# A change to a kernel

A Trainium2 kernel in Tile. Each change is traced through the code before it is run; then its result is given, and at the end why.

## The inputs

From the reference program:

~~~python
D_MODEL = 1024
BATCH = 1
SEQ = 512
DEPTH = 2
N_MIXERS = 2
RMS_EPS = 1e-6
GM_CHUNK = 128
GM_WIDTH = 2 * D_MODEL
GM_GROUPS = 8
GM_GROUP_DIM = GM_WIDTH // GM_GROUPS
RET_QK_DIM = 256
RET_HEADS = D_MODEL // RET_QK_DIM
RET_V_DIM = 2 * D_MODEL // RET_HEADS
RET_CHUNK = 128
ROPE_BASE = 10000.0
D_FF = 4 * D_MODEL
N_A = (DEPTH + 1) // 2
N_B = DEPTH // 2
kernel_name = "hybrid_gmlp_retention_trunk"
_drawn_inputs = setup_inputs
def setup_inputs(seed: int = 0) -> dict:
    key = jax.random.key(seed)
    ks = jax.random.split(key, 16)
    f32 = jnp.float32
    nrm = lambda k, shape, scale: jax.random.normal(k, shape, f32) * scale
    return {
        "x": nrm(ks[0], (BATCH, SEQ, D_MODEL), 1.0),
        "norm_mix_g": 1.0 + nrm(ks[1], (DEPTH, D_MODEL), 0.02),
        "norm_ffn_g": 1.0 + nrm(ks[2], (DEPTH, D_MODEL), 0.02),
        "a_w_in": nrm(ks[3], (N_A, D_MODEL, 2 * GM_WIDTH), D_MODEL ** -0.5),
        "a_b_in": nrm(ks[4], (N_A, 2 * GM_WIDTH), 0.02),
        "a_v_norm_g": 1.0 + nrm(ks[5], (N_A, GM_WIDTH), 0.02),
        "a_w_s": nrm(ks[6], (N_A, GM_GROUPS, GM_CHUNK, GM_CHUNK), GM_CHUNK ** -0.5),
        "a_b_s": 1.0 + nrm(ks[7], (N_A, GM_GROUPS, GM_CHUNK), 0.02),
        "a_w_out": nrm(ks[8], (N_A, GM_WIDTH, D_MODEL), GM_WIDTH ** -0.5),
        "b_w_in": nrm(ks[9], (N_B, D_MODEL, 2 * RET_HEADS * (RET_QK_DIM + RET_V_DIM)), D_MODEL ** -0.5),
        "b_head_norm_g": 1.0 + nrm(ks[10], (N_B, RET_HEADS * RET_V_DIM), 0.02),
        "b_w_out": nrm(ks[11], (N_B, RET_HEADS * RET_V_DIM, D_MODEL), (RET_HEADS * RET_V_DIM) ** -0.5),
        "mlp_w1": nrm(ks[12], (DEPTH, D_MODEL, D_FF), D_MODEL ** -0.5),
        "mlp_w2": nrm(ks[13], (DEPTH, D_FF, D_MODEL), D_FF ** -0.5),
        "final_norm_g": 1.0 + nrm(ks[14], (D_MODEL,), 0.02),
    }
def setup_inputs(seed=0):
    import zlib
    import numpy as np
    out = dict(_drawn_inputs(seed))
    spreads = {}
    factors = {'a_b_in': 2.947,
     'a_v_norm_g': 16.573,
     'a_b_s': 18.127,
     'b_head_norm_g': 147.601,
     'final_norm_g': 23.462,
     'norm_ffn_g': 4.578}
    for name, (base, spread) in spreads.items():
        noise = np.random.default_rng([zlib.crc32(name.encode()), seed]).standard_normal(out[name].shape)
        drawn = base * np.exp(spread * noise) if base else spread * noise
        out[name] = __import__('jax').numpy.asarray(drawn.astype(out[name].dtype))
    for name, factor in factors.items():
        out[name] = (out[name] * factor).astype(out[name].dtype)
    return out
~~~

## The kernel

This version passes the check below. Parts that the changes do not touch are left out, as marked.

~~~python
from contextlib import ExitStack
import numpy as np
import concourse.bass as bass
import concourse.tile as tile
from concourse import mybir
from concourse.masks import make_identity
from concourse._compat import with_exitstack
F32 = mybir.dt.float32
F32R = mybir.dt.float32r
I32 = mybir.dt.int32
AF = mybir.ActivationFunctionType
ALU = mybir.AluOpType
PSUM = bass.MemoryType.PSUM
P = 128
T = 512
D = 1024
KD = D // P
# ... lines 18 to 20 left out
H = 4
DK = 256
DV = 512
# ... lines 24 to 27 left out
        self.adds, self.over, self.next, self.slot, self.split, self.uses = adds, over, None, None, 0, 0
# ... lines 29 to 34 left out
    def __init__(self, raw, view, shape, raws=(), make=None, over=None):
# ... lines 36 to 38 left out
def pieces_f(w, rows, cols):
    out = []
    for c in range(cols[0], cols[1], 256):
        raw = Raw(w[rows[0] : rows[1], c : c + 256].rearrange("(k p) n -> p k n", p=P))
        for i in range(2):
            out.append(Piece(raw, (slice(None), slice(None), slice(i * P, (i + 1) * P)), [P, 8, P]))
    return out
def pieces_t(w, rows, cols, parts=1):
    out = []
    for r in range(rows[0], rows[1], 512):
        raw = Raw(w[r : r + 512, cols[0] : cols[1]].rearrange("(k p) n -> p k n", p=P), parts)
        for i in range(2):
            out.append(Piece(raw, (slice(None), slice(2 * i, 2 * i + 2), slice(None)), [P, 2, 512]))
    return out
def pieces_o(w, rows, cols):
    out = []
    for c in range(cols[0], cols[1], 512):
        raw = Raw(w[rows[0] : rows[1], c : c + 512].rearrange("(k p) n -> p k n", p=P))
        for i in range(2):
            out.append(Piece(raw, (slice(None), slice(None), slice(i * 256, (i + 1) * 256)), [P, 4, 256]))
    return out
@with_exitstack
def trunk(ctx, tc, x, norm_mix_g, norm_ffn_g, a_w_in, a_b_in, a_v_norm_g, a_w_s, a_b_s, a_w_out,
          b_w_in, b_head_norm_g, b_w_out, mlp_w1, mlp_w2, final_norm_g, trig, decay, out):
    nc = tc.nc
    ctx.enter_context(tc.manual_schedule())
    keep = ctx.enter_context(tc.tile_pool(name="keep", bufs=1))
    wts = ctx.enter_context(tc.tile_pool(name="wts", bufs=3))
    bigp = ctx.enter_context(tc.tile_pool(name="bigp", bufs=17))
    work = ctx.enter_context(tc.tile_pool(name="work", bufs=2))
    psum = ctx.enter_context(tc.tile_pool(name="psum", bufs=6, space=PSUM))
# ... lines 70 to 73 left out
    def tmp(name, tag, bufs=2):
        return work.tile([P, T], F32, tag=tag, name=name, bufs=bufs)
    def zt(name):
        return tmp(name, "z", 4)
    def acc(name):
        return psum.tile([P, 512], F32, tag="acc", name=name, bufs=6)
    def mis(name):
        return psum.tile([P, 512], F32, tag="mis", name=name, bufs=2)
    def f32(ap):
        return ap.bitcast(F32)
# ... lines 84 to 88 left out
    wide = keep.tile([P, D], F32, name="wide")
    rbc, r2bc = wide[:, 0:T], wide[:, T:D]
# ... lines 91 to 100 left out
    xT2 = [big([P, 4, T], F32, f"xT{b}") for b in range(2)]
    xT = [xT2[k // 4][:, k % 4, :] for k in range(KD)]
    hH, hL = [None] * KD, [None] * KD
# ... lines 104 to 117 left out
    nc.scalar.copy(out=onesr, in_=rows)
    MIX, FFN, VG, HG, BU = 0, 16, 32, 48, 64
# ... lines 120 to 127 left out
    def place(r):
        a, shape, name = raws.index(r), [P] + list(r.src.shape[1:]), f"raw{raws.index(r)}"
# ... lines 130 to 132 left out
        if used.count("own") < 2:
            r.slot = "own"
            return wts.tile(shape, F32, tag="raw", name=name, bufs=2)
# ... lines 136 to 140 left out
    def load_raws():
        while pos["raw"] < len(raws):
# ... lines 143 to 152 left out
            while r.done < r.parts:
                load_part(r)
            if hold is not None:
                hold.append(r)
# ... lines 157 to 164 left out
        held, hold = hold, None
        for r in held:
            add_up(r)
    def prep_tiles(i):
        p = order[i]
        p.hi = wts.tile(p.shape, F32R, tag="wH", name=f"wH{i}", bufs=4)
        p.lo = wts.tile(p.shape, F32R, tag="wL", name=f"wL{i}", bufs=3)
    def prep(upto, low=None):
        low = upto if low is None else low
        while pos["piece"] < min(upto, len(order)):
# ... lines 175 to 177 left out
            while any(raws.index(r) >= pos["raw"] for r in p.raws):
# ... lines 179 to 183 left out
            nc.scalar.copy(out=p.hi, in_=p.src)
            pos["piece"] += 1
        lower(low)
    def lower(low):
        while pos["low"] < min(low, len(order)):
# ... lines 189 to 194 left out
    def launch(g):
        if next(g, "end") != "end":
            pending.append(g)
    def advance():
        for g in list(pending):
            if next(g, "end") == "end":
                pending.remove(g)
    def flush():
        while pending:
# ... lines 204 to 207 left out
    def step(fn, *ps):
        for p in ps:
            order.append(p)
            for r in p.raws:
                if r not in raws:
                    r.extra = may["extra"]
                    raws.append(r)
            for r in p.raws:
                r.uses += 1
        steps.append((fn, ps))
    def do(fn):
        step(lambda: fn())
    def mm3(ps, ah, al, bh, bl, start, stop, resumed=False):
# ... lines 221 to 226 left out
    def fresh_h(k):
        if k % 4 == 0:
            for h, n in ((hH, "hH"), (hL, "hL")):
                t = big([P, 4, T], F32R, f"{n}{k}")
                h[k : k + 4] = [t[:, i, :] for i in range(4)]
    def norm_split(k, gcol):
        fresh_h(k)
        g = gT[:, gcol + k : gcol + k + 1]
        nc.vector.tensor_scalar_mul(hH[k], xT[k], g)
        nc.vector.scalar_tensor_tensor(out=hL[k], in0=xT[k], scalar=g, in1=f32(hH[k]), op0=ALU.mult, op1=ALU.subtract)
    def squares(k, gcol):
        if k == 0:
            state["ssq"] = tmp(f"ssq{gcol}", "ssq", 1)
            nc.scalar.activation(state["ssq"], xT[k], AF.Square)
        else:
            sq = tmp(f"sq{gcol}_{k}", "sq")
            nc.scalar.activation(sq, xT[k], AF.Square)
# ... lines 244 to 251 left out
    def split(src, name, low=nc.vector):
        tag = "uz" if src.shape[1] == T else "small"
        hi, lo = [work.tile(list(src.shape), F32R, tag=tag, name=f"{name}_{i}", bufs=2) for i in range(2)]
        nc.scalar.copy(out=hi, in_=src)
        low.tensor_tensor(out=lo, in0=src, in1=f32(hi), op=ALU.subtract)
        return hi, lo
    def stats(ssq, dst, scale, name, power=mhalf):
        hi, lo = split(ssq, f"st_{name}", nc.gpsimd)
        yield
        ps = mis(f"st_{name}")
        nc.tensor.matmul(ps, lhsT=onesr, rhs=hi, start=True, stop=False)
        nc.tensor.matmul(ps, lhsT=onesr, rhs=lo, start=False, stop=True)
        own = tmp(f"own_{name}", "uz")
        a = work.tile([P, NT], F32, tag="ms", name=f"ms_{name}", bufs=2)
        nc.vector.tensor_tensor(out=by_token(own), in0=by_token(ps), in1=diag_mask, op=ALU.mult)
        nc.vector.tensor_reduce(out=a, in_=by_token(own), op=ALU.add, axis=mybir.AxisListType.X)
        nc.vector.tensor_scalar(out=a, in0=a, scalar1=scale, scalar2=EPS, op0=ALU.mult, op1=ALU.add)
        nc.gpsimd.tensor_tensor(out=dst, in0=a, in1=power[:, 0:NT], op=ALU.pow)
        yield
    def by_half(v):
        return v.rearrange("p (n j) -> p n j", j=64)
    def wide_stats(ssq, dst, scale, name):
        hi, lo = split(ssq, f"st_{name}", nc.gpsimd)
        yield
        ps = mis(f"st_{name}")
        nc.tensor.matmul(ps, lhsT=onesr, rhs=hi, start=True, stop=False)
        nc.tensor.matmul(ps, lhsT=onesr, rhs=lo, start=False, stop=True)
        own = tmp(f"own_{name}", "uz")
        a, r = [work.tile([P, 8], F32, tag=t, name=f"{t}_{name}", bufs=1) for t in ("wa", "wr")]
        mask = two.unsqueeze(1).broadcast_to([P, 8, 64])
        nc.vector.tensor_tensor(out=by_half(own), in0=by_half(ps), in1=mask, op=ALU.mult)
        nc.vector.tensor_reduce(out=a, in_=by_half(own), op=ALU.add, axis=mybir.AxisListType.X)
        nc.vector.tensor_scalar(out=a, in0=a, scalar1=scale, scalar2=EPS, op0=ALU.mult, op1=ALU.add)
        rsqrt(r, a, 8)
        yield
        part = work.tile([P, 8], F32R, tag="wp", name=f"wp_{name}", bufs=1)
        nc.scalar.copy(out=part, in_=r)
        nc.vector.tensor_sub(out=part[64:P, :], in0=r[64:P, :], in1=f32(part[64:P, :]))
        dg = work.tile([P, T], F32R, tag="uz", name=f"dg_{name}", bufs=2)
        nc.vector.tensor_tensor(out=by_half(dg), in0=mask, in1=f32(part).unsqueeze(2).broadcast_to([P, 8, 64]), op=ALU.mult)
        yield
        ps = mis(f"bc_{name}")
        nc.tensor.matmul(ps, lhsT=onesr, rhs=dg, start=True, stop=True)
        nc.scalar.copy(out=dst, in_=ps)
    def spread(src, dst, name):
        d = []
        for part in split(src, f"sp_{name}"):
            dg = work.tile([P, T], F32R, tag="uz", name=f"dg{len(d)}_{name}", bufs=2)
            nc.vector.tensor_tensor(out=by_token(dg), in0=diag_mask, in1=over_tokens(f32(part)), op=ALU.mult)
            d.append(dg)
        yield
        ps = mis(f"bc_{name}")
        nc.tensor.matmul(ps, lhsT=onesr, rhs=d[0], start=True, stop=False)
        nc.tensor.matmul(ps, lhsT=onesr, rhs=d[1], start=False, stop=True)
        nc.scalar.copy(out=dst, in_=ps)
    def norm(name):
        yield from stats(state["ssq"], r4, 1.0 / D, name)
        yield from spread(r4, rbc, name)
    def norm_squares(name):
        yield from stats(state["ssq"], r2s[:, 0, :], 1.0 / D, name, mone)
        nc.vector.tensor_scalar(out=r2s[:, 1, :], in0=r2s[:, 0, :], scalar1=-1.0, scalar2=0.0, op0=ALU.mult, op1=ALU.add)
    def mm_f(p, ps, bH, bL, ks, last):
        for k in ks:
            mm3(ps, p.hi[:, k, :], p.lo[:, k, :], bH[k], bL[k], k == 0, k == last)
    def mm_o(p, t, ps, bH, bL):
        ts = slice(t * P, (t + 1) * P)
        for k in range(4):
            mm3(ps, p.hi[:, k, ts], p.lo[:, k, ts], bH[:, k, :], bL[:, k, :], k == 0, k == 3)
    def feat(p, bufs, evac, name, behind=None, bank=acc, first=False):
        def run(p):
            ps = bank(name)
            mm_f(p, ps, *bufs(), range(8), 7)
            advance()
            refill()
            if first:
                launch(evac(ps))
            if behind:
                behind()
# ... lines 330 to 340 stand in the diff
            refill()
            if behind:
                behind()
            launch(evacs[0](pa))
            launch(evacs[1](pb))
        step(run, p, q)
    def tokens(plist, bufs, evac, name, behind=None, last=None, banks=(acc,) * 4):
        accs = {}
        behind = behind or {}
        def one(i):
            def run(p):
                if i == 0:
                    for n in range(NT):
                        accs[n] = banks[n](f"{name}_{n}")
                aH, aL = bufs()
                for n in range(NT):
                    s = slice(n * P, (n + 1) * P)
                    for k in range(2):
                        kk = 2 * i + k
                        mm3(accs[n], aH[kk][:, s], aL[kk][:, s], p.hi[:, k, :], p.lo[:, k, :], kk == 0, kk == 7)
                advance()
                refill()
                if i in behind:
                    behind[i]()
                if i == 3:
                    for n in range(NT):
                        launch(evac(n, accs[n]))
            return run
        for i, p in enumerate(plist[:2] if last else plist):
            step(one(i), p)
        if last:
            step(lambda *ps: last(bufs, accs, evac, *ps), *plist[2:])
    def hs():
        return hH, hL
    fresh = set()
    def seven(w, row, col, a, dst, name, plan=range(7), behind={}, after={}, last=None, apart=False, scaled=False, swap=False):
        def part(i, j):
            r, c = row + 512 * i, col + 512 * (1 - j if swap else j)
# ... lines 379 to 384 left out
        parts, banks = {}, {}
        BANK = "acbacda" if apart else "acbacaa"
        FIRST = (0, 1, 2, 5) if apart else (0, 1, 2)
        OUT = [[((0, 0), ALU.add)], [((1, 1), ALU.add)], [((0, 0), ALU.add)], [((0, 1), ALU.subtract)], [((0, 1), ALU.add)],
               [((1, 1), ALU.subtract)], [((1, 0), ALU.add)]]
        if apart:
            OUT[3].append(((1, 1), ALU.subtract))
            OUT[5].append(((1, 0), ALU.add))
        def add_to(m, n, t, op, bank):
            m, n = 2 * m + t, 1 - n if swap else n
            v, sign = dst[n][:, m, :], op == ALU.subtract
# ... lines 396 to 398 left out
            elif scaled:
                nc.vector.scalar_tensor_tensor(out=v, in0=bank, scalar=r2s[:, int(sign), m : m + 1], in1=v, op0=ALU.mult, op1=ALU.add)
            else:
                nc.vector.tensor_tensor(out=v, in0=v, in1=bank, op=op)
        def one(s, i):
            then = dict(zip(plan, plan[1:])).get(s)
            def run(p):
                bk = BANK[s]
                if i == 0 and s in FIRST:
                    banks[bk] = [acc(f"sm{name}{bk}{t}") for t in range(2)]
                for t in range(2):
                    for k in range(2):
                        kk = 2 * i + k
                        mm3(banks[bk][t], *parts[s](kk, t), p.hi[:, k, :], p.lo[:, k, :], s in FIRST and kk == 0, kk == 3, True)
                advance()
                refill()
                if i == 0 and then is not None:
                    form(then)
                if (s, i) in behind:
                    behind[s, i]()
                if i == 1:
                    for (m, n), op in OUT[s]:
                        for t in range(2):
                            add_to(m, n, t, op, banks[bk][t])
                        fresh.discard((1 - n if swap else n, m))
                    if s in after:
                        after[s]()
            return run
        def ending(p, q):
            (m, n), op = OUT[plan[-1]][0]
            for t in range(2):
                bk = banks[BANK[plan[-1]]][t]
                for kk in range(4):
                    r = (p, q)[kk // 2]
                    mm3(bk, *parts[plan[-1]](kk, t), r.hi[:, kk % 2, :], r.lo[:, kk % 2, :], False, kk == 3, True)
                add_to(m, n, t, op, bk)
                last(t)
        def form(s):
            if s not in parts:
                parts[s] = a(s)
        turns = [lambda s=s: [step(one(s, i), pl[s][i]) for i in range(2)] for s in plan]
        if last:
            turns[-1] = lambda: step(ending, *pl[plan[-1]])
        return t1, form, turns
    lo_t, hi_t = slice(0, T // 2), slice(T // 2, T)
    def half(v):
        return v.rearrange("p (k t) -> p k t", t=T // 2)
    def side_split(sp):
        return lambda k, t: tuple(sp[:, j, k, t * P : (t + 1) * P] for j in range(2))
    def side_acts(b, name):
        sums = {}
# ... lines 450 to 457 stand in the diff
            elif s == 3:
                nc.vector.tensor_sub(out=sums["s", c], in0=sums["s", c], in1=block(0, lo_t, c))
            elif s == 4:
                nc.vector.tensor_add(out=sums["s", c], in0=sums["s", c], in1=block(1, lo_t, c))
            else:
                sums["d", c] = half(tmp(f"sd{name}{c}", "sq"))
                nc.vector.tensor_sub(out=sums["d", c], in0=block(0, lo_t, c), in1=block(0, hi_t, c))
                return sums["d", c]
            return sums["s", c]
# ... lines 467 to 472 stand in the diff
            for c in range(2):
                hi, lo = (sp[:, j, 2 * c : 2 * c + 2, :] for j in range(2))
                nc.vector.tensor_sub(out=lo, in0=vs[c], in1=f32(hi))
            return side_split(sp)
        return make
    def side_h(gcol, name):
        sums = {}
        def g(k):
            return gT[:, gcol + k : gcol + k + 1]
        def scaled(c, k0, ts):
            t = half(sums["all"][:, 2 + c, :])
            for i in range(2):
                k = k0 + 2 * c + i
                nc.scalar.activation(t[:, i, :], xT[k][:, ts], AF.Copy, scale=g(k))
            return t
        def combine(out, c, k0, ts, t):
            for i in range(2):
                k = k0 + 2 * c + i
                nc.vector.scalar_tensor_tensor(out=out[:, i, :], in0=xT[k][:, ts], scalar=g(k), in1=t[:, i, :], op0=ALU.mult, op1=ALU.subtract)
        def make(s):
            if s in (0, 2, 6):
                k0, t0 = ((0, 0), None, (4, 0), None, None, None, (4, 2))[s]
                return lambda k, t: tuple(v[k0 + k][:, (t0 + t) * P : (t0 + t + 1) * P] for v in (hH, hL))
            sp = big([P, 2, 4, T // 2], F32R, f"sp{name}{s}")
            if s == 1:
                sums["all"] = big([P, 4, T], F32, f"sa{name}")
            vs = []
            for c in range(2):
                if s in (1, 5):
                    t = scaled(c, *((4, hi_t) if s == 1 else (0, hi_t)))
                if s == 5:
                    v = t
                    combine(v, c, 0, lo_t, v)
                else:
                    v = half(sums["all"][:, c, :])
                    if s == 1:
                        combine(v, c, 0, hi_t, t)
                    else:
                        combine(v, c, 0 if s == 3 else 4, lo_t, v)
                nc.scalar.activation(sp[:, 0, 2 * c : 2 * c + 2, :], v, AF.Copy, scale=-1.0 if s == 3 else 1.0)
                vs.append(v)
            for c in range(2):
                hi, lo = (sp[:, j, 2 * c : 2 * c + 2, :] for j in range(2))
                if s == 3:
                    nc.vector.scalar_tensor_tensor(out=lo, in0=vs[c], scalar=-1.0, in1=f32(hi), op0=ALU.mult, op1=ALU.subtract)
                else:
                    nc.vector.tensor_sub(out=lo, in0=vs[c], in1=f32(hi))
            return side_split(sp)
# ... lines 521 to 535 left out
    def columns(src, lo, hi):
        n = hi - lo
        ps = mis(f"g_t{lo}")
        nc.tensor.transpose(ps[:, 0:n], src[0:n, :], ident[0:n, 0:n])
        nc.vector.tensor_copy(gT[:, lo:hi], ps[:, 0:n])
    def x_chunk(k, first=None):
        ps = (mis, acc)[k // 2 % 2](f"xt{k}")
        for n in range(NT):
            nc.tensor.transpose(ps[:, n * P : (n + 1) * P], xr2[k // 4][:, k // 2 % 2, n, (k % 2) * P : (k % 2 + 1) * P], ident)
        if first:
# ... lines 546 to 548 left out
            nc.vector.tensor_scalar_mul(hH[k], ps, g)
            first[1]()
            nc.vector.scalar_tensor_tensor(out=hL[k], in0=ps, scalar=g, in1=f32(hH[k]), op0=ALU.mult, op1=ALU.subtract)
            nc.scalar.copy(out=xT[k], in_=ps)
        else:
            nc.scalar.copy(out=xT[k], in_=ps)
            norm_split(k, MIX)
    def ws_prep():
        w = bx["ws"]
        for i in range(2):
            ps = mis(f"wst{i}")
            for g in range(4):
                nc.tensor.transpose(ps[:, g * P : (g + 1) * P], w[:, 0, 4 * i + g, :], ident)
            nc.scalar.copy(out=w[:, 1, 4 * i : 4 * i + 4, :], in_=ps.rearrange("p (g t) -> p g t", t=P))
# ... lines 563 to 565 left out
    def evac_v(j):
        def ev(n, ps):
# ... lines 568 to 570 left out
            nc.vector.scalar_tensor_tensor(out=z, in0=ps, scalar=r4[:, n : n + 1], in1=bx[j], op0=ALU.mult, op1=ALU.add)
            nc.scalar.activation(v, z, AF.Gelu_apprx_tanh)
            for _ in range(2 + n if j == 0 else 0):
                yield
            nc.scalar.activation(z, v, AF.Square, accum_out=ssqv[:, n, j : j + 1])
        return ev
    def evac_part(j, ns):
        for n in ns:
            z, v = zt(f"vz{j}_{n}"), v_raw[j][:, n, :]
            nc.vector.scalar_tensor_tensor(out=v, in0=v, scalar=r4[:, n : n + 1], in1=bx[j], op0=ALU.mult, op1=ALU.add)
            nc.scalar.activation(v, v, AF.Gelu_apprx_tanh)
            nc.scalar.activation(z, v, AF.Square, accum_out=ssqv[:, n, j : j + 1])
    def v_stats():
        s = work.tile([P, NT], F32, tag="ms", name="ssv", bufs=2)
        a = work.tile([P, NT], F32, tag="ms2", name="msv", bufs=1)
        nc.vector.tensor_reduce(out=s, in_=ssqv, op=ALU.add, axis=mybir.AxisListType.X)
        nc.vector.tensor_scalar(out=a, in0=s, scalar1=1.0 / GW, scalar2=EPS, op0=ALU.mult, op1=ALU.add)
# ... lines 588 to 593 left out
    def evac_u(f):
        def ev(ps):
# ... lines 596 to 598 left out
            while "rbc" not in state:
                yield
# ... lines 601 to 604 left out
    def gate(f):
        j, c, g = f // 4, f % 4, f // 2
        ps = mis(f"sg{f}")
        for n in range(NT):
            nc.tensor.matmul(ps[:, n * P : (n + 1) * P], lhsT=v_raw[j][:, n, c * P : (c + 1) * P], rhs=bx["ws"][:, 1, g, :], start=True, stop=True)
        def gen():
# ... lines 611 to 614 left out
            nc.vector.scalar_tensor_tensor(
# ... lines 616 to 619 left out
                op0=ALU.mult,
                op1=ALU.add,
            )
            nc.gpsimd.tensor_tensor(out=s, in0=s, in1=gu[j][:, c, :], op=ALU.mult)
            yield
            nc.scalar.copy(out=yH[j][:, c, :], in_=s)
            yield
            nc.vector.tensor_sub(out=yL[j][:, c, :], in0=s, in1=f32(yH[j][:, c, :]))
        launch(gen())
    def evac_x(gcol=None, scaled=False):
        def ev(i, ps):
            if scaled:
                t = tmp(f"xs{i}", "uz")
                nc.vector.tensor_mul(t, ps, r2bc)
                nc.vector.tensor_add(xT[i], xT[i], t)
            else:
                nc.vector.tensor_add(xT[i], xT[i], ps)
# ... lines 637 to 639 left out
    def out_piece(p, i, h, name, gcol=None, between=None, behind=None, act=None, bank=acc, scaled=False):
        ev = evac_x(gcol, scaled)
        hi, lo = act or (yH, yL)
        def run(p):
            for t in range(2):
                ps = bank(f"{name}{h}_{i}{t}")
                mm_o(p, t, ps, hi[h], lo[h])
                if t == 1:
                    advance()
                    refill()
                    if behind:
                        behind()
                elif between:
                    between()
                ev(2 * i + t, ps)
        step(run, p)
    def nxt(g, times=1):
        return lambda: [next(g, None) for _ in range(times)]
    nrm = norm("mix0")
    vl = [pieces_t(win, (0, D), (GW + 512 * j, GW + 512 * (j + 1)), parts=4 if j == 0 else 1) for j in range(4)]
# ... lines 660 to 666 left out
    def first_chunk(k):
        p = order[0]
        x_chunk(k, [lambda: nc.scalar.copy(out=p.hi[:, k, :], in_=p.raws[0].tile[:, k, :]),
                    lambda: nc.vector.tensor_sub(out=p.lo[:, k, :], in0=p.raws[0].tile[:, k, :], in1=f32(p.hi[:, k, :]))])
    def v0(i):
        def run(p):
            if i == 0:
                for n in range(NT):
                    accs0[n] = acc(f"v0_{n}")
            if i in (1, 2):
                two_chunks(i)
            for k in range(2):
# ... lines 679 to 689 left out
                for j, (h, w) in enumerate(((hH, wh), (hH, wl), (hL, wh))):
# ... lines 691 to 707 left out
    ul = [pieces_f(win, (0, D), (512 * j, 512 * (j + 1))) for j in range(4)]
    ol = [pieces_o(a_w_out[0], (512 * j, 512 * (j + 1)), (0, D)) for j in range(4)]
    def U(j, i, f=None, behind=None, bank=acc):
        feat(ul[j][i], hs, evac_u(4 * j + i), f"u{j}_{i}", (lambda: gate(f)) if f is not None else behind, bank)
    def O(j, i, f=None):
        out_piece(ol[j][i], i, j, "o", FFN if j == 3 else None, behind=(lambda: gate(f)) if f is not None else None)
# ... lines 714 to 716 left out
    def begin_v01():
        fresh.update((n, m) for n in range(2) for m in range(2))
# ... lines 719 to 728 left out
    tw, form_w, wprod = seven(win, 0, GW + 512, side_h(MIX, "w"), vq, "w", (0, 2, 1, 3, 4, 5, 6), {
# ... lines 730 to 733 left out
    do(begin_v01)
    i = j = 0
    for what in "puupupuupupupup":
        if what == "p":
            wprod[j]()
            if j == 0:
                raws.append(tw)
            j += 1
        else:
            U(i // 4, i % 4, behind={0: rbc_ready, 1: side_ahead, 5: lambda: load_bias(3, r2bc)}.get(i), bank=mis if i in (0, 2) else acc)
            i += 1
    tokens(vl[3], hs, evac_v(3), "v3", {0: lambda: evac_part(1, (2, 3)), 1: ws_prep})
    may["extra"] = False
    do(lambda: (extra.clear(), advance()))
    U(2, 0)
    do(v_stats)
# ... lines 750 to 754 left out
    do(lambda: v_scale(1))
    U(3, 2, 4)
    U(3, 3, 5)
    for i in range(4):
        O(0, i, 6 + i)
        if i == 0:
            do(lambda: v_scale(2))
    for i in range(4):
        O(1, i, 10 + i)
        if i == 0:
            do(lambda: v_scale(3))
    for i in range(4):
        O(2, i, 14 + i if i < 2 else None)
    do(flush)
    for i in range(4):
        O(3, i)
    may["extra"] = True
    aH, aL, aF, tok = {}, {}, {}, {}
    def evac_n(l, q, i):
        def ev(ps):
            b = 2 * q + i // 4
            if i % 4 == 0:
                aF[b] = big([P, 4, T], F32, f"aF{l}{q}_{i}")
            a = aF[b][:, i % 4, :]
            nc.scalar.activation(a, ps, AF.Relu)
            nc.scalar.activation(a, a, AF.Square)
            return iter(())
        return ev
    def dense(l, hooks):
        pl = pieces_f(mlp_w1[l], (0, D), (0, 1024))
        do(lambda: extra.append(big([P, 2048], F32, f"more{l}")))
        feat_late(pl[0], pl[1], hs, (evac_n(l, 0, 0), evac_n(l, 0, 1)), f"up{l}0", 7)
        for i in range(2, 8):
            feat(pl[i], hs, evac_n(l, 0, i), f"up{l}0_{i}", hooks.get(i))
        for q in range(2):
            pl = pieces_f(mlp_w1[l], (0, D), (1024 * (q + 1), 1024 * (q + 2)))
            _, form, products = seven(mlp_w2[l], 1024 * q, 0, side_acts(2 * q, f"{l}{q}"), tok, f"{l}{q}", scaled=True)
            do(lambda f=form: f(0))
            i = j = 0
            for what in "upupupupupupupu":
                if what == "p":
                    products[j]()
                    j += 1
# ... lines 798 to 811 stand in the diff
        for what in "upupuupuupuuppPpPPPPPP":
            if what == "u":
                feat(pl[i], hs, evac_n(l, 3, i), f"up{l}3_{i}", ahead.get(i), mis)
                i += 1
                if i == 5:
                    raws.append(t3)
                if i == 8:
                    more()
            else:
                left[what].pop(0)()
    nrm_f0 = norm_squares("ffn0")
    def tok0():
# ... lines 824 to 829 stand in the diff
            nc.tensor.transpose(ps[:, n * P : (n + 1) * P], tok[i // 4][:, n, (i % 4) * P : (i % 4 + 1) * P], ident)
        nc.vector.tensor_add(xT[i], xT[i], ps)
# ... lines 832 to 839 stand in the diff
    QW, KW, VW, GWT = 0, H * DK, 2 * H * DK, 2 * H * DK + H * DV
    vF, hooks = {}, {}
    t1, form_v, vprod = seven(bw, 0, VW, side_h(MIX + 8, "v"), vF, "v", (0, 2, 1, 3, 4, 5, 6), hooks)
    def more0():
# ... lines 844 to 850 stand in the diff
    def load_b():
        tab["t"] = big([P, 4, T], F32, "tab")
        tab["raw"] = [zt(f"trg{i}") for i in range(2)]
        for i in range(2):
            nc.sync.dma_start(out=tab["raw"][i], in_=trig[:, i, :])
        load_decay(0)
    def load_decay(h):
        nc.sync.dma_start(out=tab["t"][:, 2:4, :], in_=decay[:, h : h + 2, :])
    def trig_scaled():
        for i in range(2):
            nc.vector.tensor_mul(tab["t"][:, i, :], tab["raw"][i], rbc)
    def split_v(h, ns):
        if 0 in ns:
            vv[h] = [big([P, NT, DV], F32R, f"vv{n}{h}") for n in "HL"]
        for n in ns:
            hi, lo, v = vv[h][0][:, n, :], vv[h][1][:, n, :], vF[h][:, n, :]
            nc.scalar.activation(hi, v, AF.Copy, scale=r4[:, n : n + 1])
            nc.vector.scalar_tensor_tensor(out=lo, in0=v, scalar=r4[:, n : n + 1], in1=f32(hi), op0=ALU.mult, op1=ALU.subtract)
    def rope(h, which, pa, pb):
        cos, sin = tab["t"][:, 0, :], tab["t"][:, 1, :]
        if which == 0:
            qk[h] = (big([P, 4, T], F32R, f"qkH{h}"), big([P, 4, T], F32R, f"qkL{h}"))
        while "tab" not in state:
            yield
        m = [zt(f"m{h}{which}{i}") for i in range(4)]
        nc.vector.tensor_mul(m[0], pa, cos)
        nc.vector.tensor_mul(m[3], pa, sin)
        nc.vector.tensor_mul(m[1], pb, sin)
        nc.vector.tensor_mul(m[2], pb, cos)
        nc.gpsimd.tensor_tensor(out=m[0], in0=m[0], in1=m[1], op=ALU.subtract)
        nc.gpsimd.tensor_tensor(out=m[2], in0=m[2], in1=m[3], op=ALU.add)
        yield
        if h == 0:
            yield
        for i, mm in ((0, m[0]), (1, m[2])):
            hi, lo = qk[h][0][:, 2 * which + i, :], qk[h][1][:, 2 * which + i, :]
            nc.scalar.copy(out=hi, in_=mm)
            nc.vector.tensor_sub(out=lo, in0=mm, in1=f32(hi))
    def qk_pieces(h, behind, banks=acc):
        out = []
        for which in range(2):
            c0 = (QW, KW)[which] + h * DK
            pl = pieces_f(bw, (0, D), (c0, c0 + DK))
            got = []
            def evac(ps, which=which, got=got):
                got.append(ps)
                return rope(h, which, *got) if len(got) == 2 else iter(())
            for i in range(2):
                n = 2 * which + i
                out.append(lambda p=pl[i], evac=evac, n=n, bank=(acc, banks)[which]: feat(p, hs, evac, f"qk{h}{n}", behind.get(n), bank, h > 0))
        return out
    def qk_unit(h, behind={}):
        for p in qk_pieces(h, behind):
            p()
    def evac_vv(h):
        def ev(n, ps):
            if n == 0:
                vv[h] = (big([P, NT, DV], F32R, f"vvH{h}"), big([P, NT, DV], F32R, f"vvL{h}"))
            hi, lo = vv[h][0][:, n, :], vv[h][1][:, n, :]
            nc.scalar.activation(hi, ps, AF.Copy, scale=r4[:, n : n + 1])
            nc.vector.scalar_tensor_tensor(out=lo, in0=ps, scalar=r4[:, n : n + 1], in1=f32(hi), op0=ALU.mult, op1=ALU.subtract)
            return iter(())
        return ev
    def scores(h, j):
        if j == 0:
            pp[h] = (big([P, 1280], F32R, f"pH{h}"), big([P, 1280], F32R, f"pL{h}"))
        qh, ql = qk[h]
        n = T - j * P
        ps = mis(f"sc{h}{j}")
        js, iss = slice(j * P, (j + 1) * P), slice(j * P, T)
        for d in range(2):
            mm3(ps[:, :n], qh[:, 2 + d, js], ql[:, 2 + d, js], qh[:, d, iss], ql[:, d, iss], d == 0, d == 1)
        def gen():
# ... lines 924 to 926 left out
            nc.scalar.copy(out=hi, in_=pm[:, :n])
            yield
            nc.vector.tensor_sub(out=lo, in0=pm[:, :n], in1=f32(hi))
        launch(gen())
    def av(h, c):
# ... lines 932 to 935 left out
        ps = mis(f"av{h}{c}")
# ... lines 937 to 940 left out
        def gen():
# ... lines 942 to 950 left out
            if h < 3:
                nc.vector.scalar_tensor_tensor(out=o, in0=ps, scalar=gain, in1=o, op0=ALU.mult, op1=ALU.mult)
                return
            nc.scalar.activation(o, ps, AF.Copy, scale=gain)
            yield
            yield
            nc.vector.tensor_mul(o, o, gt[h][:, c, :])
        launch(gen())
    def head_norm(h):
        yield from wide_stats(state["ssqh"], r2bc, 1.0 / DV, f"h{h}")
    def make_y(h, cs):
# ... lines 962 to 964 left out
        def gen():
            for c in cs:
                nc.vector.tensor_mul(oo[h][:, c, :], oo[h][:, c, :], r2bc)
                nc.scalar.copy(out=yH[h][:, c, :], in_=oo[h][:, c, :])
# ... lines 969 to 971 left out
            yield
        launch(gen())
    def evac_g(h, c):
        def ev(ps):
# ... lines 976 to 979 left out
            nc.scalar.activation(gt[h][:, c, :], z, AF.Silu)
            return iter(())
        return ev
    def v_unit(h, behind=None):
        tokens(pieces_t(bw, (0, D), (VW + h * DV, VW + (h + 1) * DV)), hs, evac_vv(h), f"vv{h}", behind)
    def g_pieces(h, behind={}, banks=(acc,) * 4):
        pl = pieces_f(bw, (0, D), (GWT + h * DV, GWT + (h + 1) * DV))
        return [lambda i=i: feat(pl[i], hs, evac_g(h, i), f"g{h}_{i}", behind.get(i), banks[i]) for i in range(4)]
    def g_unit(h, behind):
        for p in g_pieces(h, behind):
            p()
    def o_unit(h, gcol=None, behind=None):
        behind = behind or {}
        pl = pieces_o(b_w_out[0], (h * DV, (h + 1) * DV), (0, D))
        for i in range(4):
            out_piece(pl[i], i, h, "ro", gcol, between=behind.get((i, 0)), behind=behind.get(i))
    def each(fn, h):
        return {i: (lambda i=i: fn(h, i)) for i in range(4)}
    def finish_head(h):
        g = head_norm(h)
        return {0: nxt(g, 3), (2, 0): nxt(g), 2: lambda: make_y(h, (0, 1)), 3: lambda: make_y(h, (2, 3))}
    def both(*fns):
        return lambda: [f() for f in fns]
    def with_scores(h, of):
        hn, sc = head_norm(of), each(scores, h)
        fin = {0: nxt(hn), 1: nxt(hn, 2), 2: both(nxt(hn), lambda: make_y(of, (0, 1))), 3: lambda: make_y(of, (2, 3))}
        return {i: both(sc[i], fin[i]) for i in range(4)}
    def begin_values():
        extra.extend(big([P, 2048], F32, f"morev{i}") for i in range(2))
        fresh.update((n, m) for n in range(2) for m in range(2))
        for n in range(2):
            vF[n] = big([P, NT, DV], F32, f"vF{n}")
        load_b()
        form_v(0)
    def norm_ready():
# ... lines 1015 to 1026 stand in the diff
    sc = each(scores, 0)
    qk_unit(1, {0: both(sc[0], lambda: split_v(0, range(4))), 1: sc[1], 2: sc[2], 3: sc[3]})
    g_unit(1, each(av, 0))
    vs = with_scores(1, 0)
    v_unit(2, {0: vs[0], 1: both(vs[1], lambda: split_v(1, (0, 1))), 2: both(lambda: split_v(1, (2, 3)), vs[2]), 3: vs[3]})
    do(lambda: load_decay(2))
    g_unit(2, each(av, 1))
    o_unit(0, behind=finish_head(1))
    qk_unit(2)
    o_unit(1, behind=each(scores, 2))
    qk_unit(3, each(av, 2))
    v_unit(3, with_scores(3, 2))
    g_unit(3, each(av, 3))
    o_unit(2, behind=finish_head(3))
    o_unit(H - 1, gcol=FFN + 8)
    may["extra"] = True
    def to_tokens(c, n):
        if n == 0:
            tok[c] = big([P, NT, 512], F32, f"xtok{c}")
        ps = mis(f"tt{c}{n}")
        for k in range(4):
            nc.tensor.transpose(ps[:, k * P : (k + 1) * P], xT[4 * c + k][:, n * P : (n + 1) * P], ident)
        nc.scalar.copy(out=tok[c][:, n, :], in_=ps)
    nrm_f1 = norm_squares("ffn1")
    def half_done(n, c):
        xv = tok[c][:, n, :]
        nc.scalar.activation(tmp(f"fsq{c}{n}", "sq"), xv, AF.Square, accum_out=ssf[:, n, c : c + 1])
        nc.vector.tensor_scalar(out=ms0[:, n : n + 1], in0=ssf[:, n, c : c + 1], scalar1=1.0 / D, scalar2=EPS, op0=ALU.mult, op1=ALU.add)
        nc.gpsimd.tensor_tensor(out=xv, in0=xv, in1=wide[:, 512 * c : 512 * (c + 1)], op=ALU.mult)
    fin = {}
    def total(n, c):
        nc.scalar.activation(tmp(f"fsq{c}{n}", "sq"), tok[c][:, n, :], AF.Square, accum_out=ssf[:, n, c : c + 1])
    def root(n, c):
        a, y = [work.tile([P, 1], F32, tag=f"f{i}", name=f"f{i}_{n}", bufs=2) for i in "ay"]
        nc.vector.scalar_tensor_tensor(out=a, in0=ssf[:, n, c : c + 1], scalar=1.0 / D, in1=ms0[:, n : n + 1], op0=ALU.mult, op1=ALU.add)
        rsqrt(y, a, 1)
        fin[n] = y
    def way_out(n, c):
        for i in (0, 1) if c is None else (c, 1 - c):
            cols, o = slice(512 * i, 512 * (i + 1)), zt(f"out{i}{n}")
            if i == c:
                nc.vector.scalar_tensor_tensor(out=o, in0=tok[i][:, n, :], scalar=fin[n], in1=wide[:, cols], op0=ALU.mult, op1=ALU.mult)
            else:
                nc.scalar.activation(o, tok[i][:, n, :], AF.Copy, scale=fin[n])
            (nc.sync if i == c or c is None else nc.scalar).dma_start(out=out[0, n * P : (n + 1) * P, cols], in_=o)
    def first_out():
        prep(len(order))
        for n in (0, 1):
            total(n, 1)
        for n in (0, 1):
            nc.gpsimd.tensor_tensor(out=tok[1][:, n, :], in0=tok[1][:, n, :], in1=wide[:, 512:D], op=ALU.mult)
        for n in (0, 1):
            root(n, 1)
        for n in (0, 1):
            way_out(n, None)
    def last_out(t):
        total(2 + t, 0)
        if t == 1:
            way_out(2, 0)
        root(2 + t, 0)
        if t == 1:
            way_out(3, 0)
    tt = {2: [(0, 0), (0, 1)], 3: [(0, 2)], 4: [(0, 3)], 5: [(1, 0)], 6: [(1, 1)], 7: [(1, 2), (1, 3)]}
    norms = {2: nxt(nrm_f1), 3: nxt(nrm_f1), 4: nxt(nrm_f1)}
    def behind_up0(i):
        for a in tt[i]:
            to_tokens(*a)
        if i in norms:
            norms[i]()
    def load_gain():
        nc.sync.dma_start(out=wide, in_=final_norm_g.partition_broadcast(P))
    dense(1, {i: (lambda i=i: behind_up0(i)) for i in tt})
    def more1():
        do(load_gain)
        do(lambda: extra.append(big([P, 2048], F32, "more12")))
    dense_end(1, {
# ... lines 1103 to 1109 stand in the diff
        load_part(raws[0])
    load_x(1)
    load_part(raws[0])
    load_part(raws[0])
    load_x(2)
    load_raws()
    load_x(3)
    for i in range(1, 5):
        nc.sync.dma_start(out=rows[(i - 1) * 16 : i * 16, :], in_=vecs[i])
    load_a()
    load_ahead()
    def warm_up(n):
        warm = mis("warm")
        for _ in range(n):
            nc.tensor.matmul(warm[:, 0:P], lhsT=ident, rhs=ident, start=True, stop=True)
    warm_up(5)
    columns(rows2, 0, 16)
    prep_tiles(0)
    first_chunk(0)
    warm_up(2)
    pos["piece"] = pos["low"] = raws[0].split = 1
    for fn, ps in steps:
        pos["done"] += len(ps)
        fn(*ps)
        refill()
    flush()
_INS = ["x", "norm_mix_g", "norm_ffn_g", "a_w_in", "a_b_in", "a_v_norm_g", "a_w_s", "a_b_s", "a_w_out",
        "b_w_in", "b_head_norm_g", "b_w_out", "mlp_w1", "mlp_w2", "final_norm_g"]
_OUTS = [((1, T, D), "float32")]
def _tables():
    f = np.float32
    lin = np.arange(DK // 2, dtype=f) * f(1.0 / (DK // 2 - 1))
    lin[-1] = 1.0
    inv = f(1.0) / np.power(10000.0, lin.astype(np.float64)).astype(f)
    ang = (np.arange(T, dtype=f)[:, None] * inv[None, :]).astype(np.float64)
# ... lines 1145 to 1148 left out
    dec = (dec * DK**-0.5).astype(f).transpose(1, 0, 2)
    return np.ascontiguousarray(trig), np.ascontiguousarray(dec)
def kernel(**inputs):
# ... lines 1152 to 1158 left out
    for name, a in given:
        a = np.ascontiguousarray(a)
        arrays[f"in_{name}_dram"] = a
        args.append(nc.dram_tensor(f"in_{name}_dram", a.shape, mybir.dt.from_np(a.dtype), kind="ExternalInput").ap())
    for i, (shape, dtype) in enumerate(_OUTS):
        dt = mybir.dt.from_np(np.dtype(dtype))
        args.append(nc.dram_tensor(f"out_{i}_dram", shape, dt, kind="ExternalOutput").ap())
# ... lines 1166 to 1170 left out
~~~

## The check

Each version is built for the chip and then run in the instruction-level simulator with its race detector on. The run must end, and the outputs must be finite and agree with the reference within bounds. A version can fail by a data race, a semaphore race, a deadlock, NaN or inf, wrong values, a read of memory that it has not written, or a refusal by the build. The simulator fills memory that was never written with NaN and refuses most reads of bytes that still belong to an earlier tile. Tile gives a tile its slot at its first write; tiles of one tag take their slots in the order in which the code first writes them, while other ready work may be reordered; a deadlock over slots is found when the kernel is built. The race detector takes semaphore waits and drains, with what follows from them, as order. Queue order serves between TensorE's matmuls and transposes, except in the row-tile case below; on another engine it does not order a compute instruction's write after an earlier compute instruction's read, whatever the distance. It also counts as data races, when nothing orders them, two engines on one PSUM bank and 32-partition quadrant, reads included; two matmuls from different row tiles of one tiling mode into one bank and quadrant; and two Pool instructions in which different Q7 cores both read or both write the same 16 partitions, the cores being counted from each operand's start partition. A wait on an engine's compute instruction covers its earlier compute instructions. Most reads of SBUF or PSUM bytes last written under another tensor's name are refused, padding included.

## Change 1, to the kernel above

~~~diff
--- before.py
+++ after.py
@@ -330,11 +330,13 @@
             if not first:
                 launch(evac(ps))
         step(run, p)
-    def feat_late(p, q, bufs, evacs, name, cut, behind=None):
+    def feat_late(p, q, bufs, evacs, name, cut, behind=None, between=None):
         def run(p, q):
             pa, pb = acc(f"{name}a"), acc(f"{name}b")
             flush()
             for ks in (range(cut), range(cut, 8)):
+                if between and ks[0]:
+                    between()
                 for r, ps in ((p, pa), (q, pb)):
                     mm_f(r, ps, *bufs(), ks, 7)
             advance()
@@ -450,8 +452,6 @@
         def block(h, ts, c):
             return aF[b + h][:, 2 * c : 2 * c + 2, ts]
         def src(s, c):
-            if s in (0, 2, 6):
-                return block(*((0, lo_t), None, (1, lo_t), None, None, None, (1, hi_t))[s], c)
             if s == 1:
                 sums["s", c] = half(tmp(f"sa{name}{c}", "uz"))
                 nc.vector.tensor_sub(out=sums["s", c], in0=block(0, hi_t, c), in1=block(1, hi_t, c))
@@ -467,6 +467,12 @@
         def make(s):
             sp = big([P, 2, 4, T // 2], F32R, f"sp{name}{s}")
             vs = []
+            if s in (0, 2, 6):
+                h, ts = {0: (0, lo_t), 2: (1, lo_t), 6: (1, hi_t)}[s]
+                v = aF[b + h][:, :, ts]
+                nc.scalar.copy(out=sp[:, 0], in_=v)
+                nc.vector.tensor_sub(out=sp[:, 1], in0=v, in1=f32(sp[:, 0]))
+                return side_split(sp)
             for c in range(2):
                 vs.append(src(s, c))
                 nc.scalar.copy(out=sp[:, 0, 2 * c : 2 * c + 2, :], in_=vs[c])
@@ -798,14 +804,17 @@
                 else:
                     feat(pl[i], hs, evac_n(l, q + 1, i), f"up{l}{q + 1}_{i}", bank=mis)
                     i += 1
-    def dense_end(l, after3, last, more, swap=False, late={}):
+    def dense_end(l, after3, last, more, swap=False, hooked={}):
         pl = pieces_f(mlp_w1[l], (0, D), (3072, 4096))
         hooks2, hooks3 = {}, {}
         _, form2, prod2 = seven(mlp_w2[l], 2048, 0, side_acts(4, f"{l}2"), tok, f"{l}2", (0, 1, 2, 3, 5, 4, 6), hooks2, scaled=True)
-        t3, form3, prod3 = seven(mlp_w2[l], 3072, 0, side_acts(6, f"{l}3"), tok, f"{l}3", (1, 0, 2, 3, 4, 5, 6), hooks3, after3, last, True, True, swap)
+        plan = (1, 0, 2, 3, 4, 5, 6) if last else (0, 1, 3, 2, 5, 4, 6)
+        t3, form3, prod3 = seven(mlp_w2[l], 3072, 0, side_acts(6, f"{l}3"), tok, f"{l}3", plan, hooks3, after3, last, bool(last), True, swap)
         ahead = {5: lambda: form3(0), 6: lambda: form2(4), 7: lambda: form3(5)}
         hooks2.update({(5, 0): lambda: form3(1), (6, 0): lambda: form3(3)})
-        hooks3.update({(1, 0): lambda: form3(2), (0, 0): lambda: form3(4), (3, 0): lambda: form3(6), **late})
+        hooks3.update({(1, 0): lambda: form3(2), (0, 0): lambda: form3(4), (3, 0): lambda: form3(6)} if last else
+                      {(0, 0): lambda: form3(2), (1, 0): lambda: form3(4), (3, 0): lambda: form3(6)})
+        hooks3.update(hooked)
         do(lambda: form2(0))
         i = 0
         left = {"p": list(prod2), "P": list(prod3)}
@@ -824,6 +833,7 @@
         for c in range(2):
             tok[c] = big([P, NT, 512], F32, f"ytok{c}")
         fresh.update((n, m) for n in range(2) for m in range(2))
+    late = []
     def back(i):
         ps = mis(f"yt{i}")
         for n in range(NT):
@@ -832,8 +842,12 @@
         fresh_h(i)
         g = gT[:, MIX + 8 + i : MIX + 9 + i]
         nc.scalar.activation(hH[i], xT[i], AF.Copy, scale=g)
-        nc.vector.scalar_tensor_tensor(out=hL[i], in0=xT[i], scalar=g, in1=f32(hH[i]), op0=ALU.mult, op1=ALU.subtract)
         squares(i, MIX + 8)
+        back_low()
+        late.append(lambda: nc.vector.scalar_tensor_tensor(out=hL[i], in0=xT[i], scalar=g, in1=f32(hH[i]), op0=ALU.mult, op1=ALU.subtract))
+    def back_low():
+        while late:
+            late.pop()()
     do(tok0)
     dense(0, {2: nxt(nrm_f0), 3: nxt(nrm_f0), 4: nxt(nrm_f0)})
     bw = b_w_in[0]
@@ -844,7 +858,7 @@
         do(lambda: extra.append(big([P, 2048], F32, "more02")))
     dense_end(0, {}, None, more0, True, {(6, 0): lambda: [back(i) for i in (0, 1)]})
     do(lambda: extra.clear())
-    do(lambda: [back(i) for i in (2, 3)])
+    do(lambda: [back(i) for i in (2, 3)] + [back_low()])
     nrm1 = norm("mix1")
     tab, qk, vv, pp, oo, gt = {}, {}, {}, {}, {}, {}
     POFF = [0, 512, 896, 1152]
@@ -1015,12 +1029,18 @@
         next(nrm1, None)
         trig_scaled()
         state["tab"] = True
-    hooks.update({(0, 0): lambda: [back(i) for i in (4, 5)], (0, 1): lambda: [back(i) for i in (6, 7)],
-                  (2, 1): nxt(nrm1), (1, 0): norm_ready})
+    hooks.update({(0, 1): lambda: [back(i) for i in (4, 5)], (2, 0): nxt(nrm1), (2, 1): nxt(nrm1), (1, 0): norm_ready})
     do(begin_values)
-    turns = qk_pieces(0, {0: nxt(nrm1, 2)}, mis) + g_pieces(0, banks=(acc, mis) * 2)
-    left = {"v": list(vprod), "t": turns}
-    for what in "vvttvtvtvttvtvt":
+    qs = pieces_f(bw, (0, D), (QW, QW + DK))
+    got0 = []
+    def evac_q(ps):
+        got0.append(ps)
+        return rope(0, 0, *got0) if len(got0) == 2 else iter(())
+    turns = qk_pieces(0, {}, mis)[2:] + g_pieces(0, banks=(acc, mis) * 2)
+    left = {"v": vprod[1:], "t": turns}
+    vprod[0]()
+    feat_late(qs[0], qs[1], hs, (evac_q, evac_q), "qk0", 4, between=(lambda: [back(i) for i in (6, 7)] + [back_low()]), behind=nxt(nrm1))
+    for what in "vtvtvtvtvtvt":
         left[what].pop(0)()
     may["extra"] = False
     do(lambda: extra.clear())
@@ -1103,7 +1123,7 @@
         2: lambda: [half_done(n, 0) for n in (0, 1)],
         4: lambda: prep(len(order), len(order) - 1),
         5: lambda: [half_done(n, 1) for n in (2, 3)],
-    }, last_out, more1, late={(5, 0): first_out})
+    }, last_out, more1, hooked={(5, 0): first_out})
     for h in range(2):
         load_x(0, h)
         raws[0].tile = raws[0].tile or place(raws[0])
~~~

### Trace

1. Hunks in order.
- `feat_late` gains `between`, run before the second K range; it uses two `acc` banks.
- `side_acts`: forms 0, 2 and 6 become one copy and one subtract over `[P,4,256]`.
- `dense_end`: `late` becomes `hooked`. Without `last`, the plan is (0,1,3,2,5,4,6), `apart` is False and the hooks move.
- `back`: the `hL` write is deferred through the list `late`, which `back_low` empties.
- Value phase: the `back` calls and the `nrm1` steps move. The Q pieces go through `feat_late` on `acc`. The turn order becomes `vtvtvtvtvtvt`. Tags touched: `z` (4), `mis` (2), `acc` (6), `big`.
- The final call uses `hooked=`.

2. Side forms. `aF[b + h][:, :, ts]` is `[P,4,256]`, and so is `sp[:, 0]`. ScalarE writes the high half. VectorE reads two SBUF operands that both start at partition 0 and writes the low half. With s=0, (h,ts) is (0,lo); s=2 gives (1,lo); s=6 gives (1,hi). These are the entries removed from `src`. Closed.

3. New plan with `BANK = "acbacaa"`. Bank a runs 0, 3, 5, 6; bank c runs 1, 4; bank b runs 2. `FIRST` restarts only 0, 1 and 2. Outputs: after 3, a = P0+P3, subtracted into (0,1). After 5, a is subtracted into (1,1). After 6 it is added into (1,0). Bank c gives (1,1) after 1 and (0,1) after 4. The order within each bank matches the default plan's, so the sums agree. Closed by the `OUT` table.

4. Is each form made before use, and the running sum in order? 0, 5, 1 and 3 are formed ahead. (0,0) forms 2, (1,0) forms 4, (3,0) forms 6. Form 4 follows form 3, as `sums["s", c]` needs. When 6 is formed, 0 and 1 are spent, so parts 3, 2, 5, 4 and 6 are alive: five. The old plan also reached five at its second product. Closed.

5. Is `tok[0]` final when hook (6,0) calls `back(0)` and `back(1)`? With `swap`, column 0 takes the n=1 outputs, written by 1, 3, 5 and 4. All precede 6. Closed.

6. Deferred `hL`. `back(0)` appends; `back(1)` empties and appends; `back(2)` and `back(3)` continue, then `back_low()`. So `hL[0..3]` are written before value product 0 reads `v[k0 + k]` for k 0..3. `back(4)` and `back(5)` at (0,1) leave `hL[5]` pending; `back(6)` writes it, `back(7)` writes `hL[6]`, and `back_low` writes `hL[7]`. The lambda's `i` and `g` belong to each call. In `feat_late` with cut 4 the first range reads chunks 0..3, then `between` runs, then chunks 4..7 are read. Closed.

7. PSUM in the value phase. `acc`: a takes 2, Q takes 2, b takes 2, making 6. Then c needs 2; b's adds are issued at (2,1), so two banks come free. Q's pair stays until its rope. `mis`: K's first bank is held from its step, and the `bc_` bank of the norm takes the other, freed by the copy to `rbc`; K's second bank then takes it. No shortage.

8. Steps of `nrm1`. `norm` has three yields and an end. `behind` gives the split, (2,0) the statistics, (2,1) the diagonals, and `norm_ready` at (1,0) the broadcast. Four calls, all after `back(7)` completes `ssq`. Closed.

9. Rope timing. `zt` gives tag `z` with 4 slots, and each rope takes four: `m = [zt(...) for i in range(4)]`. `load_b` also takes two for `tab["raw"]`, last read in `trig_scaled`. Do the Q and K ropes still stay apart?
- Old order `vvttvtvt…`: 0, 2, q0, q1, 1, k0, 3, k1. `tab` is set at (1,0). At (1,1) `advance` issues Q's multiplies and Pool ops and stops at the first `yield`. At k0 it stops at the `if h == 0` yield. At (3,0) it issues Q's copies and subtracts. K's rope is launched at k1, after them.
- New order: 0, Q pair, 2, k0, 1, k1, 3. The six v turns are `vprod[1:]`, that is 2, 1, 3, 4, 5, 6; the t turns are k0, k1, g0..g3.

10. The new order, step by step.
- Q pair: `evac_q(pb)` returns `rope(0, 0, …)`, which waits at `while "tab" not in state`.
- (2,0), (2,1), k0: still waiting. k0's evac returns `iter(())`.
- (1,0): `advance()` precedes `behind`, so Q still waits; then `norm_ready` sets `tab`.
- (1,1): Q writes its `m[0]`, `m[3]`, `m[1]`, `m[2]` and issues the two Pool ops. First yield.
- k1: `advance()` takes Q to the second yield, issuing nothing. Then `if not first: launch(evac(ps))` starts `rope(0, 1, …)`. `tab` is set, so K's four multiplies are issued at once.
- (3,0): only here does `advance` issue Q's `nc.scalar.copy(out=hi, in_=mm)` and `nc.vector.tensor_sub(out=lo, in0=mm, in1=f32(hi))`.

11. Slots at k1. Q's `m[1]` and `m[3]` are last read by the Pool ops, so two slots come free. Q's `m[0]` and `m[2]` still have the copies and subtracts of (3,0) ahead. K writes `m[0]` and `m[3]` into the two free slots. K's third first write, `nc.vector.tensor_mul(m[1], pb, sin)`, needs a slot of Q's `m[0]` or `m[2]`. That slot is released after a `tensor_sub` that comes later on the same VectorE queue. The Trainium skill's page on TensorE gives VectorE a strict FIFO queue, so the later subtract cannot pass the waiting multiply. The cycle is: K's multiply waits for a slot, the slot waits for Q's subtract, and the subtract stands behind K's multiply.

12. Could anything separate them? `norm_ready` as printed does only `next`, `trig_scaled` and the flag; it has no `advance`. `refill`'s body is left out. Could the builder lift Q's subtract over K's multiply? The kernel enters `tc.manual_schedule()`, so the issue order appears to be the written one. If ready work were still reordered, Q's subtract could go first and the cycle would vanish; that is the one doubt. For h > 0 there is one yield and `first=True`, so Q's subtracts are issued at K's first piece and the pattern does not occur there.

13. Remaining places. g0 and g2 take `acc` after b and Q are free. `flush` in the Q pair runs before the rope is launched, so it does not spin. `hooked={(5, 0): first_out}` carries the former `late` unchanged.

14. Weighing. The values, banks and deferred low halves close. The one fault is tag `z`: K's rope needs four slots while Q's rope still holds two, whose last readers are issued later on the same engine. Under the written order it is certain, and it is met when the kernel is built. The forecast is a deadlock over slots.

Verdict before the run: it deadlocks (chance of passing: 17 in 100).

### Result

The version deadlocked.

~~~text
DeadlockException: Deadlock detected!
Tile raw82_4914 (needed by I-4915, InstDMACopy from kernel.py::126) is waiting for a slot of tag 'raw' of pool 'wts' (bufs=2); all of that tag's slots are held by raw77_4726, raw78_4728.
Tile m011_4825 (needed by I-4830, InstTensorTensor from kernel.py::892) is waiting for a slot of tag 'z' of pool 'work' (bufs=4); all of that tag's slots are held by m000_4778, m002_4780, m010_4824, m013_4827.
If the tiles on a line above must be live at the same time, raise bufs= for their tag or give some of them another tag.
  line 1186, in kernel: with _tile.TileContext(nc) as tc:
~~~

## Trying a fix

Steps 10 and 11 found it. m011 is the third first write of K's rope in tag z, whose four slots are held by Q's m000 and m002 and K's m010 and m013. The raw82 load, waiting on raw77 and raw78, is likely a knock-on of the stalled queues.

~~~diff
--- before.py
+++ after.py
@@ -1041,5 +1041,5 @@
     vprod[0]()
     feat_late(qs[0], qs[1], hs, (evac_q, evac_q), "qk0", 4, between=(lambda: [back(i) for i in (6, 7)] + [back_low()]), behind=nxt(nrm1))
-    for what in "vtvtvtvtvtvt":
+    for what in "vtvvtvttvtvt":
         left[what].pop(0)()
     may["extra"] = False
~~~

Product 3 now runs before k1. Its first `advance` issues Q's copies and subtracts, so K's multiplies find every slot with its last reader already queued. From product 3 on, the order is that of the passing kernel, which keeps the `big` and `z` turns of the gates. K's first bank stays in `mis` over products 1 and 3, leaving one for the norm. The remaining risk is `big` or `raw` slots around the new Q pair, which rest on left-out lines. Chance of passing: 77 in 100.

The patched version passed the check.

The run confirms that the new turn order frees the `z` slots in time and that the left-out lines hold no further fault for the check; the patched version was not run on a chip. The forecast's "Its first `advance` issues Q's copies" is false: the one at (3,0) spends the `if h == 0` yield, and (3,1) issues them. The patch cures the fault for the check, giving up the strict alternation of turns. That yield may be another place to mend; no run shown tries it.

## Why change 1 failed

The rule that decides the case is that a tile's first write waits for the last reader of the slot's earlier tile, so that reader must not itself depend on this write, as it does here by being issued later on the same engine's queue. It follows from Tile's slots and from the written order. In the earlier kernel, k0 and value product 3 lay between value product 1 and k1. The `advance()` at k0 spent the extra yield, and the one at (3,0) issued Q's copies and subtracts before K's rope was launched.

On a chip. The build stops while the instructions are being ordered, so no program exists and nothing reaches a chip.

The trace in hindsight. Steps 10 and 11 decided it, and the message bears them out. Step 12 left one doubt, whether the builder could lift Q's subtract over K's multiply; the result settles that it did not. The `raw` line of the message was not foreseen. The patched version passes with product 3 ahead of k1, which supports the count of yields as the cause.

To carry over. When turns are reordered around generators advanced once per step, recount the yields between one generator's first writes and the last reads of its tiles, and, where the tag has too few slots for both generators' tiles, check that none of those reads stands behind a write that waits for its slot.
